# A change to a kernel

A Trainium2 kernel in Tile. Each change is traced through the code before it is run; then its result is given, and at the end why.

## The inputs

From the reference program:

~~~python
D_MODEL = 1024
BATCH = 1
SEQ = 128
DEPTH = 1
DEC_BATCH = 1
DEC_SEQ = 512
PAST_LEN = 128
GRID_W = 64
D_HYENA = 1024
N_HEADS = 16
HEAD_DIM = 64
D_ATTN = N_HEADS * HEAD_DIM
WIN_ROWS_MAX = 8
WIN_COLS = 16
FILTER_EMB = 33
FILTER_BANDS = (FILTER_EMB - 1) // 2
FILTER_HIDDEN = 64
DECAY_TARGET = 1e-2
FAST_DECAY_PCT = 0.3
SLOW_DECAY_PCT = 1.5
MIN_DECAY = math.log(DECAY_TARGET) / SLOW_DECAY_PCT
MAX_DECAY = math.log(DECAY_TARGET) / FAST_DECAY_PCT
DECAY_SHIFT = 0.05
LN_EPS = 1e-5
ALPHA = (2.0 * DEPTH) ** 0.25
BETA = (8.0 * DEPTH) ** -0.25
D_IN = 4 * D_HYENA + 4 * D_ATTN + 2 * D_MODEL
NEG_INF = -1e30
kernel_name = "hyena_natten_gated_deepnorm_step"
_drawn_inputs = setup_inputs
def setup_inputs(seed: int = 0) -> dict:
    key = jax.random.key(seed)
    ks = jax.random.split(key, 24)
    def nrm(k, shape, s):
        return jax.random.normal(k, shape, jnp.float32) * s
    return {
        "x_prompt": nrm(ks[0], (BATCH, SEQ, D_MODEL), 1.0),
        "x_sample": nrm(ks[1], (DEC_BATCH, DEC_SEQ, D_MODEL), 1.0),
        "c": nrm(ks[2], (DEC_BATCH, D_MODEL), 1.0),
        "cache_k": nrm(ks[3], (DEC_BATCH, DEPTH, PAST_LEN, N_HEADS, HEAD_DIM), 1.0),
        "cache_v": nrm(ks[4], (DEC_BATCH, DEPTH, PAST_LEN, N_HEADS, HEAD_DIM), 1.0),
        "c_ctx": nrm(ks[5], (D_MODEL,), 1.0),
        "w_ada": nrm(ks[6], (DEPTH, D_MODEL, 3 * D_MODEL), 0.5 * D_MODEL ** -0.5),
        "b_ada": nrm(ks[7], (DEPTH, 3 * D_MODEL), 0.02),
        "w_in": nrm(ks[8], (DEPTH, D_MODEL, D_IN), D_MODEL ** -0.5),
        "conv_w": nrm(ks[9], (DEPTH, 3, 3 * D_HYENA), 0.5),
        "conv_b": nrm(ks[10], (DEPTH, 3 * D_HYENA), 0.02),
        "filt_w1": nrm(ks[11], (DEPTH, FILTER_EMB, FILTER_HIDDEN), FILTER_EMB ** -0.5),
        "filt_b1": nrm(ks[12], (DEPTH, FILTER_HIDDEN), 0.1),
        "filt_w2": nrm(ks[13], (DEPTH, FILTER_HIDDEN, FILTER_HIDDEN), FILTER_HIDDEN ** -0.5),
        "filt_b2": nrm(ks[14], (DEPTH, FILTER_HIDDEN), 0.1),
        "filt_w3": nrm(ks[15], (DEPTH, FILTER_HIDDEN, 2 * D_HYENA), 0.1 * FILTER_HIDDEN ** -0.5),
        "filt_freq": 1.0 + nrm(ks[16], (DEPTH, 2, FILTER_HIDDEN), 0.1),
        "hyena_d": nrm(ks[17], (DEPTH, D_HYENA), 0.5),
        "rpb": nrm(ks[18], (DEPTH, N_HEADS, 2 * WIN_ROWS_MAX - 1, 2 * WIN_COLS - 1), 0.1),
        "w_bh": nrm(ks[19], (DEPTH, D_HYENA, D_MODEL), BETA * D_HYENA ** -0.5),
        "w_ba": nrm(ks[20], (DEPTH, D_ATTN, D_MODEL), BETA * D_ATTN ** -0.5),
        "w_out": nrm(ks[21], (DEPTH, D_MODEL, D_MODEL), BETA * D_MODEL ** -0.5),
        "ln_g": 1.0 + nrm(ks[22], (DEPTH, D_MODEL), 0.01),
        "ln_b": nrm(ks[23], (DEPTH, D_MODEL), 0.01),
    }
def setup_inputs(seed=0):
    import zlib
    import numpy as np
    out = dict(_drawn_inputs(seed))
    spreads = {}
    factors = {'c': 2.863,
     'cache_k': 8.0,
     'cache_v': 8.0,
     'conv_w': 3.017,
     'conv_b': 8.0,
     'filt_w1': 4.364,
     'filt_b1': 8.0,
     'filt_w2': 4.569,
     'filt_b2': 8.0,
     'filt_w3': 4.2,
     'filt_freq': 8.0,
     'hyena_d': 4.01,
     'rpb': 8.0,
     'w_bh': 3.058,
     'w_ba': 4.928,
     'w_out': 2.879,
     'ln_g': 5.65,
     'ln_b': 5.817}
    for name, (base, spread) in spreads.items():
        noise = np.random.default_rng([zlib.crc32(name.encode()), seed]).standard_normal(out[name].shape)
        drawn = base * np.exp(spread * noise) if base else spread * noise
        out[name] = __import__('jax').numpy.asarray(drawn.astype(out[name].dtype))
    for name, factor in factors.items():
        out[name] = (out[name] * factor).astype(out[name].dtype)
    return out
~~~

## The kernel

This version passes the check below. Parts that the changes do not touch are left out, as marked.

~~~python
import math
from contextlib import ExitStack
import numpy as np
import concourse.bass as bass
import concourse.tile as tile
from concourse import mybir
from concourse._compat import with_exitstack
F32 = mybir.dt.float32
F32R = mybir.dt.float32r
AF = mybir.ActivationFunctionType
ALU = mybir.AluOpType
PSUM = bass.MemoryType.PSUM
D = 1024
LP = 128
LS = 512
NK = 8
NT = 640
HALF = 320
PC = 0
SC = 128
B7, B01 = slice(128, 192), slice(192, 320)
GAP = SC + 1
NG = LP + 1 + LS
ALPHA = 2.0 ** 0.25
LN_EPS = 1e-5
DECAY0 = float(np.float32(1.0) + np.float32(0.05))
BIG = 1e30
T_Q, T_K, T_V, T_GA, T_MH, T_MA, T_BH, T_BA, T_WO = 32, 40, 48, 56, 64, 72, 80, 88, 96
PACKS = (
# ... lines 30 to 33 left out
KP = slice(768, 896)
KWIN = ((0, 320), (64, 448), (320, 704), (448, 768))
TWIN = ((0, 320), (320, 704), (320, 704), (704, 1024))
@with_exitstack
def tile_hyena_natten_step(ctx: ExitStack, tc: tile.TileContext, a, o):
    nc = tc.nc
    P = 128
    def f(ap):
        return ap.bitcast(F32)
    def fr(ap):
        return ap.bitcast(F32R)
    def two(t):
        return t.rearrange("p (a b) -> p a b", a=2)
    pinned = [True]
    last = []
    def load_to(dst, src):
        ins = nc.sync.dma_start(dst, src)
        last[:] = [ins]
        if pinned[0]:
            tc.keep_in_program_order(ins)
    def weave(main, side, n_main, n_side):
        done, taken = 0, 0
        for _ in main:
            done += 1
            while taken * n_main < done * n_side:
                if next(side, StopIteration) is StopIteration:
                    break
                taken += 1
        for _ in side:
            pass
    def now(gen):
        while True:
            try:
                next(gen)
            except StopIteration as end:
                return end.value
    left, right = ctx.enter_context(ExitStack()), ctx.enter_context(ExitStack())
    const = left.enter_context(tc.tile_pool(name="const", bufs=1))
    wp = left.enter_context(tc.tile_pool(name="wp", bufs=2))
    yhp = left.enter_context(tc.tile_pool(name="yhp", bufs=1))
    hp = right.enter_context(tc.tile_pool(name="hp", bufs=1, side="right"))
    ps_mm = ctx.enter_context(tc.tile_pool(name="ps_mm", bufs=4, space=PSUM))
    ps_ax = ctx.enter_context(tc.tile_pool(name="ps_ax", bufs=4, space=PSUM))
    def aux(name):
        return ps_ax.tile([P, 512], F32, tag="aux", name=name)
    def acc(name):
        return ps_mm.tile([P, 512], F32, tag="mm", name=name)
    def split(dst_h, dst_l, src, eng=None):
        hi = nc.scalar.activation(dst_h, src, AF.Copy)
        return hi, (eng or nc.vector).tensor_tensor(dst_l, src, f(dst_h), op=ALU.subtract)
    def row(pool, tag, name, dt=F32, bufs=NK + 1):
        return pool.tile([P, NT], dt, tag=tag, bufs=bufs, name=name)
    out = {"yh": {}}
    dram = ctx.enter_context(tc.tile_pool(name="dram", bufs=1, space=bass.MemoryType.DRAM))
    yh_d, ya_d, mh_d, ma_d = (dram.tile([NK, P, NT], F32, tag=t, name=t) for t in ("yh_d", "ya_d", "mh_d", "ma_d"))
    def load_pack(i):
        pack = const.tile([P, sum(n for _, n in PACKS[i])], F32, tag=f"pack{i}", name=f"pack{i}")
        load_to(pack[:], a[f"pack{i}"])
        c0 = 0
        for name, n in PACKS[i]:
            out[name] = pack[:, c0 : c0 + n]
            c0 += n
    load_pack(0)
    cc, sel = out["cc"], out["sel"]
    bss = const.tile([P, 2, NK], F32, tag="bss", name="bss")
    hH = hp.tile([P, NK, NT], F32R, tag="hH", name="hH")
    hL = hp.tile([P, NK, NT], F32R, tag="hL", name="hL")
    st = const.tile([P, NK, 32], F32, tag="st", name="st")
    early, raws, banks = {}, {}, {}
    def wraw(i):
        raws[i] = wp.tile([P, 1024], F32, tag="raw", name=f"raw{i}")
        load_to(raws[i][:], a["wall"][i])
    def wtile(i, eng=None, dst=None, width=P):
# ... lines 107 to 110 left out
        if dst is None:
            wh = wp.tile([P, 1024], F32R, tag="wh", name=f"wh{i}")
            wl = wp.tile([P, 1024], F32R, tag="wl", bufs=3, name=f"wl{i}")
            dst = [wh[:]], [wl[:]]
        raw, n = raws.pop(i), 1024 // len(dst[0])
# ... lines 116 to 123 left out
        return [[w[c // n][:, c % n : c % n + width] for c in range(0, 1024, width)] for w in dst]
    def mm3(out, lh, ll, rh, rl, start=True, stop=True):
        nc.tensor.matmul(out, lh, rh, start=start, stop=False, skip_group_check=True)
        nc.tensor.matmul(out, lh, rl, start=False, stop=False, skip_group_check=True)
        nc.tensor.matmul(out, ll, rh, start=False, stop=stop, skip_group_check=True)
    def bank(i, ps_pair=None):
        return ps_pair or [acc(f"mm{i}_{hf}") for hf in range(2)]
    def accumulate(ps, w, k, xh, xl, lead=(0, 1, 2)):
        passes = (w[0], xh), (w[0], xl), (w[1], xh)
        for i in lead:
            wt, x = passes[i]
            for hf in range(2):
                nc.tensor.matmul(
                    ps[hf][:, :HALF], wt[k], x[:, hf * HALF : (hf + 1) * HALF],
                    start=(i == 0 and k == 0), stop=(i == lead[2] and k == NK - 1), skip_group_check=True,
                )
    def proj(i, xh=None, xl=None, eng=None):
        if i in banks:
            return banks.pop(i)
        w = wtile(i, eng)
        ps = bank(i)
        for k in range(NK):
            accumulate(ps, w, k, xh[k] if xh else hH[:, k], xl[k] if xl else hL[:, k])
            if k < NK - 1:
                yield
        return ps
    hy = ctx.enter_context(ExitStack())
    hyc = hy.enter_context(tc.tile_pool(name="hyc", bufs=1, side="right"))
    hid = hyc.tile([P, 640], F32R, tag="hid", name="hid")
    hw = hy.enter_context(tc.tile_pool(name="hw", bufs=1, side="right"))
    hwa_stack = ctx.enter_context(ExitStack())
    hwa = hwa_stack.enter_context(tc.tile_pool(name="hwa", bufs=1))
    def temp(tag, name, bufs=1):
        return hw.tile([P, NT], F32, tag=tag, bufs=bufs, name=name)
# ... lines 158 to 160 left out
    MAGIC = 12582912.0
# ... lines 162 to 164 left out
        ps = [aux(f"ps_f{n}{hf}") for hf in range(2)]
# ... lines 166 to 182 left out
    def hidden_layers():
        hf1 = temp("u", "hf1", 4)[:64]
        yield from sin_layer(64, out["fs1"], out["fw1"][:33], out["zemb"], hf1)
        hf2 = temp("minus", "hf2")[:]
        yield from sin_layer(P, out["fs2"], out["fw2"][:64], hf1, hf2)
        nc.scalar.activation(hid[:], hf2, AF.Copy)
        nc.vector.tensor_tensor(hid[64:], hf2[64:], f(hid[64:]), op=ALU.subtract)
    nc.gpsimd.memset(st[:], 0.0)
    def ada(ch, ps, raw):
        load_to(raw, a["wada"][ch])
        for t in range(2):
            for j in range(4):
                kt = 4 * t + j
                nc.tensor.matmul(
                    ps[32 * j : 32 * j + 32, :], st[:, kt, :], raw[:, P * kt : P * kt + P],
                    start=(t == 0), stop=(t == 1), skip_group_check=True, tile_position=(0, 32 * j),
                )
    def prologue():
# ... lines 201 to 206 left out
        def work(items, ps):
            for item in items.split():
                if item[0] == "w":
                    for _ in range(int(item[1:])):
                        nc.tensor.matmul(ps[:, 256:], hid[:, :P], hid[:, :256], start=True, stop=True, skip_group_check=True)
                else:
                    i, j = int(item[0]), int(item[1])
                    accumulate(banks[i], early[i], j, hH[:, j], hL[:, j], lead=(0, 1, 2) if j < 1 else (0, 2, 1))
        def begin(i, dst=None, ps_pair=None):
            early[i] = wtile(i, dst=dst)
            banks[i] = bank(i, ps_pair)
        def step(n):
            for _ in range(n):
                next(filt, None)
        th0 = const.tile([P, 2 * NK], F32, tag="th0", name="th0")
        spare = const.tile([P, 1], F32, tag="spare", name="spare")
# ... lines 223 to 230 left out
        for k in range(NK):
            psa = aux(f"adaT{k}")
            wt = hw.tile([P, 2048], F32, tag="XWFXWFXW"[k], name=f"ada{k}")
# ... lines 234 to 236 left out
            row_ = hwa.tile([P, 2 * P], F32, tag="fb", bufs=2, name=f"row{k}")
# ... lines 238 to 257 left out
            mod = const.tile([P, 2, 2], F32, tag="mod", bufs=4, name=f"mod{k}")
# ... lines 259 to 262 left out
            hx = hwa.tile([P, NT], F32, tag="cv", bufs=2, name=f"hx{k}")
# ... lines 264 to 274 left out
            elif k == 7:
                w9 = hw.tile([P, 2, 1024], F32R, tag="X", name="w9")
                early[9] = wtile(9, dst=([w9[:, 0]], [w9[:, 1]]))
                load_filter(0)
                out["dft"] = hw.tile([P, 2560], F32, tag="F", name="draw")
# ... lines 280 to 284 left out
    dftH = hyc.tile([P, 2, 5, 2, P], F32R, tag="dftH", name="dftH")
    dftL = hyc.tile([P, 2, 5, 2, P], F32R, tag="dftL", name="dftL")
    ndH = hyc.tile([P, 2, P], F32R, tag="ndH", name="ndH")
    ndL = hyc.tile([P, 2, P], F32R, tag="ndL", name="ndL")
    def dft_consts():
        raw = out["dft"]
        for i in range(4):
            cs = slice(i * 640, i * 640 + 640)
            for ins in split(dftH[:].rearrange("p a b c d -> p (a b c d)")[:, cs], dftL[:].rearrange("p a b c d -> p (a b c d)")[:, cs], raw[:, cs]):
                tc.keep_in_program_order(ins)
        for nd, src in ((ndH, dftH), (ndL, dftL)):
            nc.scalar.activation(nd[:], f(src[:, 0, 3]), AF.Copy, scale=-1.0)
    def dft_pair(ps, cls, c_src, s_src):
        for i, (sh, sl) in enumerate((c_src, s_src)):
            mm3(ps[i], dftH[:, 0, cls, i, :], dftL[:, 0, cls, i, :], sh, sl)
    pre = {}
    def load_decay(q, cls):
        pre[q, cls] = hwa.tile([P, 256], F32, tag="dec", bufs=2, name=f"dec{q}_{cls}")
        load_to(pre[q, cls][:], a["decay"][:, q, cls])
    def load_filter(q):
        pre[q] = hwa.tile([P, 512], F32, tag="sd", bufs=2, name=f"w3_{q}")
        load_to(pre[q][:], a["fw3"][:, q])
        load_decay(q, 0)
        load_decay(q, 2)
    def filter_spectrum(q):
# ... lines 310 to 312 left out
        w3h = hwa.tile([P, 512], F32R, tag="w3h", name=f"w3h_{q}")
        w3l = hwa.tile([P, 512], F32R, tag="w3l", name=f"w3l_{q}")
        w3s = hwa.tile([P, 2, 256], F32, tag="fb", bufs=2, name=f"w3s_{q}")
# ... lines 316 to 324 left out
        hyd = out[f"hyd{q}"] = const.tile([P, 2], F32, tag="hyd", bufs=2, name=f"hyd{q}")
        nc.vector.scalar_tensor_tensor(hyd[:], pb0[:, :2], -DECAY0, out["hyd"][:, 2 * q : 2 * q + 2], op0=ALU.mult, op1=ALU.add)
        def src(cls):
# ... lines 328 to 334 left out
            sd = hwa.tile([P, 2, 256], F32, tag="fb", bufs=2, name=f"sd{q}_{cls}")
            nc.vector.tensor_tensor(sd[:], two(ps[:]), dec[:].unsqueeze(1).to_broadcast([P, 2, 256]), op=ALU.mult)
            sh = hw.tile([P, 2, 256], F32R, tag="shl", bufs=4, name=f"sh{q}_{cls}")
            sl = hw.tile([P, 2, 256], F32R, tag="shl", bufs=4, name=f"sl{q}_{cls}")
# ... lines 339 to 342 left out
        x = hw.tile([P, 10, 256], F32, tag="F", name=f"F{q}")
# ... lines 344 to 377 left out
        pp = aux(f"fp{q}")
# ... lines 379 to 381 left out
    N_FILTER = 11
    zss = []
    for i in range(2):
        zs = hwa.tile([P, 644], F32, tag=f"zs{i}", name=f"zs{i}")
# ... lines 386 to 389 left out
    def by_row(t):
        return t.rearrange("p (r b c) -> p r b c", r=8, b=8)
    def from_blocks(t, n):
        return t.rearrange("p (b r c) -> p r b c", b=n, r=8)
    def gapped_product(y, x):
        nc.vector.tensor_tensor(y[:, :LP], y[:, :LP], x[:, :LP], op=ALU.mult)
        xs, yb = by_row(x[:, GAP:NG]), y[:, SC : SC + LS]
        for b0, n, src in ((0, 1, xs[:, :, 7:8]), (1, 7, xs[:, :, 0:7])):
            ys = from_blocks(yb[:, 64 * b0 : 64 * (b0 + n)], n)
            nc.vector.tensor_tensor(ys, ys, src, op=ALU.mult)
    def conv_tile(i, dst):
# ... lines 401 to 407 left out
        nc.scalar.activation(nat[:, :, 0:2], from_blocks(lo[:, B01], 2), AF.Copy)
        nc.scalar.activation(nat[:, :, 2:7], from_blocks(hi[:, :HALF], 5), AF.Copy)
        d = dst[:, :NG]
        nc.scalar.activation(d, zs[:, 1 : 1 + NG], AF.Identity, scale=convw[:, i, 1:2], bias=convw[:, i, 3:4])
        for c in (0, 2):
            nc.vector.scalar_tensor_tensor(d, zs[:, c : c + NG], convw[:, i, c : c + 1], d, op0=ALU.mult, op1=ALU.add)
    CS = (slice(0, HALF), slice(HALF, NT))
    def gate(th, p):
        nc.vector.scalar_tensor_tensor(th, th, 1.0, p[:, :HALF], op0=ALU.add, op1=ALU.mult)
    def gate_tile(i, dst, eng=None):
        ps = yield from proj(i, eng=eng)
        for p, cs in zip(ps, CS):
            nc.scalar.activation(dst[:, cs], p[:, :HALF], AF.Tanh, scale=0.5)
            gate(dst[:, cs], p)
    def quarter_head(q):
        us = []
        out[f"u{q}"] = us
        for i in range(2):
            n = 2 * q + i
            u = hw.tile([P, NG + 1], F32, tag="u", bufs=4, name=f"u{n}")
            x1 = hwa.tile([P, NG + 1], F32, tag="cv", bufs=2, name=f"x1_{n}")
# ... lines 429 to 435 left out
    def gate_conv(n):
        if n in half_done:
            gapped_product(out["yh"][n], out[f"u{n // 2}"][n % 2])
            nc.sync.dma_start(yh_d[n], out["yh"][n][:])
        half_done.add(n)
    def quarter_tail(q):
        yh = out["yh"]
        for i in range(2):
            n = 2 * q + i
            x0 = hwa.tile([P, NG + 1], F32, tag="cv", bufs=2, name=f"x0_{n}")
            yield from conv_tile(16 + n, x0)
            yield
            yh[n] = row(yhp, "yh", f"yh{n}")
            yield from gate_tile(24 + n, yh[n][:], "dma")
            gapped_product(yh[n], x0)
            gate_conv(n)
            yield
    def long_conv(q):
        us, F, ident = out[f"u{q}"], out[f"F{q}"], out["ident"]
        def src(cls):
            ps = aux(f"ut{q}_{cls}")
            for i in range(2):
                s = us[i][:, GAP + cls : NG : 4] if cls < 4 else us[i][:, :LP]
                nc.tensor.transpose(ps[:, i * P : i * P + P], s, ident)
            uh = hw.tile([P, 256], F32R, tag="uhl", bufs=4, name=f"uh{q}_{cls}")
            ul = hw.tile([P, 256], F32R, tag="uhl", bufs=4, name=f"ul{q}_{cls}")
            split(uh[:], ul[:], ps[:, :256])
            return (uh[:], ul[:]), (uh[:], ul[:])
        X = hw.tile([P, 10, 256], F32, tag="X", name=f"X{q}")
        e = hw.tile([P, 4, 256], F32, tag="e", name=f"e_X{q}")
        plus = hw.tile([P, 4, 256], F32, tag="plus", name=f"pl_X{q}")
        minus = hw.tile([P, 4, 256], F32, tag="minus", name=f"mi_X{q}")
        for g in range(2):
            srcs = [src(2 * g), src(2 * g + 1)]
            yield
            pc = aux(f"c{g}_X{q}")
            psn = aux(f"s{g}_X{q}")
            for i in range(2):
                dft_pair((pc[:, 256 * i : 256 * i + 256], psn[:, 256 * i : 256 * i + 256]), 2 * g + i, *srcs[i])
            if g == 0:
                nc.scalar.activation(e[:, 0:2], two(pc[:]), AF.Copy)
                nc.scalar.activation(e[:, 2:4], two(psn[:]), AF.Copy)
            else:
                nc.vector.tensor_tensor(plus[:, 0:2], e[:, 0:2], two(pc[:]), op=ALU.add)
# ... lines 480 to 483 left out
        s4 = src(4)
        pp = aux(f"p_X{q}")
        dft_pair((pp[:, 0:256], pp[:, 256:512]), 4, *s4)
        nc.scalar.activation(X[:, 4:10:5], two(pp[:]), AF.Copy)
        nc.vector.tensor_tensor(X[:, 0:6:5], plus[:, 0:4:2], plus[:, 1:4:2], op=ALU.add)
        nc.vector.tensor_tensor(X[:, 1:7:5], plus[:, 0:4:2], plus[:, 1:4:2], op=ALU.subtract)
# ... lines 490 to 493 left out
        W = hw.tile([P, 10, 256], F32, tag="W", name=f"W{q}")
# ... lines 495 to 499 left out
        R = out[f"R{q}"] = X
# ... lines 501 to 504 left out
    def long_conv_back(q):
        us, ident, hyd, R, W = out[f"u{q}"], out["ident"], out[f"hyd{q}"], out[f"R{q}"], out[f"W{q}"]
        ab = hw.tile([P, 4, 256], F32, tag="plus", name=f"ab{q}")
        gd = hw.tile([P, 4, 256], F32, tag="minus", name=f"gd{q}")
# ... lines 509 to 522 left out
        ye = hw.tile([P, 4, 256], F32, tag="e", name=f"ye{q}")
        yp = hw.tile([P, 256], F32, tag="minus", name=f"yep{q}")
        for g, rs_ in enumerate(((0, 2), (1, 3), (4,))):
            pb = aux(f"yb{q}_{g}")
            dst = ye[:, 2 * g : 2 * g + 2] if g < 2 else yp[:]
            for i, r in enumerate(rs_):
                s = pq[:, r : r + 6 : 5] if r < 4 else R[:, 4:10:5]
                ph = hw.tile([P, 2, 256], F32R, tag="shl", bufs=4, name=f"ph{q}_{r}")
                pl = hw.tile([P, 2, 256], F32R, tag="shl", bufs=4, name=f"pl{q}_{r}")
                split(ph[:], pl[:], s)
                for c in range(2):
# ... lines 534 to 536 left out
                    )
            nc.scalar.activation(dst, two(pb[:]) if g < 2 else pb[:, :256], AF.Copy)
            yield
        outp = aux(f"yp{q}")
        for i in range(2):
            nc.tensor.transpose(outp[:, i * P : i * P + P], yp[:, i * P : i * P + P], ident)
        for i in range(2):
            up = us[i][:, :LP]
# ... lines 545 to 547 left out
        for i in range(2):
            n = 2 * q + i
            oy = aux(f"y{n}")
            for j, r in enumerate((0, 2, 1, 3)):
                nc.tensor.transpose(oy[:, r * P : r * P + P], ye[:, j, i * P : i * P + P], ident)
            uv = us[i][:, GAP:NG].rearrange("p (m r) -> p r m", r=4)
            nc.vector.scalar_tensor_tensor(
# ... lines 555 to 558 left out
    N_CONV, N_BACK = 10, 9
    def braid(x, y):
        gens = [x, y]
        while gens:
            for g in list(gens):
                if next(g, StopIteration) is StopIteration:
                    gens.remove(g)
                else:
                    yield
    def chain(*gens):
        for g in gens:
            yield from g
    with tc.manual_schedule(engines={mybir.EngineType.PE, mybir.EngineType.DVE, mybir.EngineType.Activation}):
        prologue()
    tc.keep_in_program_order(last[0])
    head = quarter_head(0)
    next(head)
    dft_consts()
    weave(head, filter_spectrum(0), 2 + NK, N_FILTER)
    pinned[0] = False
    for q in range(3):
        weave(chain(quarter_head(q + 1), quarter_tail(q)), chain(long_conv(q), braid(long_conv_back(q), filter_spectrum(q + 1))),
              8 * NK, N_CONV + N_BACK + N_FILTER)
    ident = out["ident"]
    def rows(h):
        return slice(64 * h, 64 * h + 64)
    def blk(b, n):
        return slice(LP + 64 * b, LP + 64 * (b + n))
    PS_ = slice(PC, PC + LP)
    SLOT = dict(q=NT, ql=NT, k=896, kl=896, v=5 * 256)
    def slot(j, tag, name, dt=F32):
        pool = out["slots_l" if j % 2 == 0 else "slots_q" if tag[0] == "q" else "slots_r"]
        return pool.tile([P, SLOT[tag]], dt, tag=tag, name=name)
    def whole(t):
        return t
    def heads_of(t):
        return two(t)[:, :, :P]
    def q_half(j, hf, src):
        if f"q{j}" not in out:
            out[f"q{j}"], out[f"ql{j}"] = [slot(j, t, f"{t}{j}", F32R) for t in ("q", "ql")]
        q, ql = out[f"q{j}"], out[f"ql{j}"]
        parts = (
            ((slice(256, 576), slice(0, HALF)),) if hf else
            ((slice(0, 128), slice(0, 128)), (slice(128, 256), slice(192, 320)), (slice(576, NT), B7))
        )
        for cs, ss in parts:
            nc.scalar.activation(q[:, cs], src[:, ss], AF.Copy, scale=-0.125)
        for cs, ss in parts:
            nc.vector.scalar_tensor_tensor(ql[:, cs], src[:, ss], -0.125, f(q[:, cs]), op0=ALU.mult, op1=ALU.subtract)
    def queries(j):
        for hf, p in enumerate((yield from proj(T_Q + j))):
            q_half(j, hf, p[:, :HALF])
        yield
    def cached_keys(j):
        raw = out[f"ck{j}"] = const.tile([P, 196], F32, tag="pack1", name=f"ck{j}")[:, :P]
        load_to(raw, a["ck"][j])
    def k_half(j, hf, src, psum=True):
        if f"k{j}" not in out:
            out[f"k{j}"], out[f"kl{j}"] = [slot(j, t, f"{t}{j}", F32R) for t in ("k", "kl")]
        k, kl = out[f"k{j}"], out[f"kl{j}"]
        parts = (
            ((slice(128, 192), whole, src[:, :64]), (slice(320, 832), heads_of, two(src[:, 64:HALF]))) if hf else
            ((slice(704, 768), whole, src[:, B7]), (slice(0, 128), whole, src[:, B01]), (KP, whole, src[:, PS_]))
        )
        for cs, shape, x in parts:
            nc.scalar.activation(shape(k[:, cs]), x, AF.Copy)
        if not hf:
            kp = src[:, PS_]
            if psum:
                kp = const.tile([P, P], F32, tag="kp", name=f"kp{j}")[:]
                nc.scalar.activation(kp, src[:, PS_], AF.Copy)
            nc.sync.dma_start(o["new_kT"][j], kp)
        for cs, shape, x in parts:
            nc.vector.tensor_tensor(shape(kl[:, cs]), x, f(shape(k[:, cs])), op=ALU.subtract)
        if not hf:
            raw = out[f"ck{j}"]
            nc.scalar.activation(heads_of(k[:, 192:704]), raw.unsqueeze(1).to_broadcast([P, 2, P]), AF.Copy)
            for cs in (slice(192, 320), slice(448, 576)):
                nc.vector.tensor_tensor(kl[:, cs], raw, f(k[:, cs]), op=ALU.subtract)
    def keys(j):
        cached_keys(j)
        for hf, p in enumerate((yield from proj(T_K + j))):
            k_half(j, hf, p[:, :HALF])
        yield
    def values(m):
        w = [wtile(T_V + 2 * m + i, width=256) for i in range(2)]
        ps = [acc(f"v{m}_{i}") for i in range(2)]
        v = slot(m, "v", f"v{m}")
        out[f"v{m}"] = v
        def passes(k):
            wh, wl = w[k // 4][0][k % 4], w[k // 4][1][k % 4]
            return ((hH, wh, k == 0, False), (hL, wh, False, False), (hH, wl, False, k == NK - 1))
        for half in range(2):
            ks = range(4 * half, 4 * half + 4)
            for k in ks:
                for x, wk, first, last in passes(k):
                    for t in range(4):
                        nc.tensor.matmul(
                            ps[t // 2][:, t % 2 * 256 : t % 2 * 256 + 256], x[:, k, P * t : P * t + P], wk,
                            start=first and t % 2 == 0, stop=last, skip_group_check=True,
                        )
                yield
            if half:
                for i in range(2):
                    nc.scalar.activation(v[:, 512 * i : 512 * i + 512], ps[i][:], AF.Copy)
            else:
                pe = acc(f"ve{m}")
            for k in ks:
                for x, wk, first, last in passes(k):
                    nc.tensor.matmul(pe[:, :256], x[:, k, P * 4 :], wk, start=first, stop=last, skip_group_check=True)
            yield
        nc.scalar.activation(v[:, 1024:], pe[:, :256], AF.Copy)
        nc.sync.dma_start(o["new_v"][:, m * 256 : m * 256 + 256], v[:, :256])
        yield
    N_VALUES = 11
    def hand_over():
        yield from quarter_tail(3)
        hwa_stack.close()
        out["slots_l"] = left.enter_context(tc.tile_pool(name="slots_l", bufs=1))
        out["slots_q"] = left.enter_context(tc.tile_pool(name="slots_q", bufs=1))
        yield from chain(queries(0), keys(0), values(0), gate_a(0), queries(1))
        out["slots_r"] = left.enter_context(tc.tile_pool(name="slots_r", bufs=1))
        yield from chain(keys(1), values(1))
    tail = ctx.enter_context(ExitStack())
    ac = ctx.enter_context(ExitStack())
    tms, edges, biases = [], {}, {}
    def attention_setup():
        nonlocal at, mask, sp, tp
        hy.close()
        sp = ac.enter_context(tc.tile_pool(name="sp", bufs=1, side="right"))
        tp = left.enter_context(tc.tile_pool(name="tp", bufs=1))
        at = ac.enter_context(tc.tile_pool(name="at", bufs=1, side="right"))
        mask = at.tile([P, 640], F32, tag="mask", name="mask")
        load_to(mask[:], a["mask"])
        for i in range(4):
            tm = at.tile([P, 1024], F32, tag=f"tm{i}", name=f"tm{i}")
# ... lines 695 to 698 left out
        for b, c in ((0, 0), (3, 320)):
            for h in range(2):
                edges[b, h] = at.tile([P, 384], F32, tag=f"edge{b}{h}", name=f"edge{b}{h}")
                nc.gpsimd.memset(edges[b, h][:, c : c + 64], 0.0)
        yield
    at = mask = sp = tp = None
    def bias_tile(hd):
        tb = at.tile([P, 256], F32, tag="tb", bufs=2, name=f"tb{hd}")
        load_to(tb[:], a["rpbT"][hd])
        tm = tms[hd % 4]
        ins = nc.gpsimd.tensor_tensor(tm[:, :192], mask[:, :192], tb[:, 64:], op=ALU.subtract)
        if hd > 1:
            tc.keep_in_program_order(ins)
        nc.gpsimd.tensor_tensor(two(tm[:, 320:832])[:, :, :P], two(mask[:, 192:448]), two(tb[:]), op=ALU.subtract)
        nc.gpsimd.tensor_tensor(tm[:, 832:], mask[:, 448:], tb[:, :192], op=ALU.subtract)
        return tm
    def score(dst, j, qs, ks):
        q, ql, k, kl = (out[f"{t}{j}"] for t in ("q", "ql", "k", "kl"))
        for i, (x, y) in enumerate(((q, k), (ql, k), (q, kl))):
            for h in range(2):
                nc.tensor.matmul(dst[h], x[rows(h), qs], y[rows(h), ks], start=i == 0, stop=i == 2, skip_group_check=True)
    def scores(j, b, s):
        lo, hi = KWIN[b]
        score([t[:, : hi - lo] for t in s], j, blk(2 * b, 2), slice(lo, hi))
    LIVE = (slice(64, 384), slice(0, 384), slice(0, 384), slice(0, 320))
    def probs(j, b, s, tm):
        lo, hi = TWIN[b]
        res = []
        for h in range(2):
            p = edges[b, h] if b in (0, 3) else at.tile([P, 384], F32, tag="p", bufs=5, name=f"p{j}_{h}_{b}")
            pv = p[:, LIVE[b]]
            sm = at.tile([P, 3], F32, tag="sm", bufs=8, name=f"sm{j}_{h}_{b}")
            ins = nc.vector.tensor_tensor_reduce(
                pv, s[h][:, : hi - lo], tm[h][:, lo:hi], 1.0, 3.0e38, ALU.add, ALU.min, accum_out=sm[:, 0:1]
            )
            if j < 2 and h == 0:
# ... lines 735 to 740 left out
    CHUNKS = (
# ... lines 742 to 744 left out
        ((4, 128), (1, 256), (None, 0)),
    )
    def transposed(j, b, ps):
        res = []
        for h in range(2):
            pt = aux(f"pt{j}_{h}_{b}")
            for i, (_, c) in enumerate(CHUNKS[b]):
                nc.tensor.transpose(pt[:, i * P : i * P + P], ps[h][:, c : c + P], ident)
            ptS = at.tile([P, 384], F32, tag="pts", bufs=5, name=f"pts{j}_{h}_{b}")
            nc.scalar.activation(ptS[:], pt[:, :384], AF.Copy)
            res.append(ptS)
        return res
    def pvm(dst, lhs, rhs, start, stop):
        nc.tensor.matmul(dst, lhs, rhs, start=start, stop=stop, skip_group_check=True)
    head = {}
    def block_scores(n, s):
        j, b = divmod(n, 4)
        if b == 0:
            cv = at.tile([P, P], F32, tag="cacheV", bufs=2, name=f"cv{j}")
            load_to(cv[:], a["cv"][:, j * P : j * P + P])
            head[j] = dict(cv=cv, tm=biases.pop(j))
            score([t[:, 384:512] for t in s], j, slice(0, LP), KP)
        scores(j, b, s)
    def block_probs(n, s):
        j, b = divmod(n, 4)
        st_ = head[j]
        if b == 0:
            pp = st_["pp"] = at.tile([P, 2, P], F32, tag="p", bufs=5, name=f"pp{j}")
            sm = at.tile([P, 3, 2], F32, tag="smp", bufs=2, name=f"smp{j}")
            for h in range(2):
                nc.vector.tensor_reduce(sm[:, 0, h : h + 1], s[h][:, 384:512], axis=mybir.AxisListType.X, op=ALU.min)
                nc.scalar.activation(
                    pp[:, h], s[h][:, 384:512], AF.Exp, scale=-1.0, bias=sm[:, 0, h : h + 1], accum_out=sm[:, 1, h : h + 1]
                )
        st_[b] = probs(j, b, s, st_["tm"])
        if b == 0:
            nc.vector.reciprocal(sm[:, 2], sm[:, 1])
            for h in range(2):
                nc.gpsimd.tensor_scalar_mul(pp[:, h], pp[:, h], sm[:, 2, h : h + 1])
        if b == 1 and j + 1 < NK:
            biases[j + 1] = [bias_tile(2 * j + 2 + h) for h in range(2)]
    def val(j, t, h):
        c = 256 * t + P * (j % 2) + 64 * h
        return out[f"v{j // 2}"][:, c : c + 64]
    def gated(j, o_, *spans):
        yo = tp.tile([P, P], F32, tag="yo", bufs=3, name=f"yo{j}")
        c0 = 0
        for cols in spans:
            n = cols.stop - cols.start
            nc.vector.tensor_tensor(yo[:, c0 : c0 + n], out[f"sg{j}"][:, cols], o_[:, c0 : c0 + n], op=ALU.mult)
            (nc.scalar if j == 7 else nc.sync).dma_start(ya_d[j][:, cols], yo[:, c0 : c0 + n])
            c0 += n
    def block_values(n, o_):
        j, b = divmod(n, 4)
        for i, (t, _) in enumerate(CHUNKS[b]):
            for h in range(2):
                lhs = head[j]["cv"][:, rows(h)] if t is None else val(j, t, h)
                pvm(o_[rows(h)], lhs, head[j]["t", b][h][:, i * P : i * P + P], i == 0, i == 2)
        gated(j, o_, *((slice(192 + P * b, 320 + P * b),) if b < 3 else (slice(576, NT), B7)))
    def prompt_values(j, o_):
        for h in range(2):
            pvm(o_[rows(h)], val(j, 0, h), head[j]["ptp"][:, h * P : h * P + P], True, True)
        gated(j, o_, PS_)
    def tiled(i):
        ns = [n for n in (2 * i, 2 * i + 1) if n < 4 * NK]
        ss = {n: [aux(f"s{n}_{h}") for h in range(2)] for n in ns} or {0: [aux(f"ov{i}_{h}") for h in range(2)]}
        spare = [t[:, 384:] for n, pair in ss.items() if n % 4 or not ns for t in pair]
        for n in ns:
            block_scores(n, ss[n])
        for n in (2 * i - 4, 2 * i - 3):
            if n >= 0:
                block_values(n, spare.pop(0))
        j, b = divmod(2 * i - 4, 4)
        if b == 2 and j >= 0:
            if not spare:
                spare.append(aux(f"op{j}")[:, 384:])
            prompt_values(j, spare.pop(0))
            del head[j]
        for n in ns:
            block_probs(n, ss[n])
    def turned(i):
        for n in (2 * i - 2, 2 * i - 1):
            j, b = divmod(n, 4)
            st_ = head[j]
            if b == 0:
                pt = aux(f"ptp{j}")
                for h in range(2):
                    nc.tensor.transpose(pt[:, h * P : h * P + P], st_["pp"][:, h], ident)
                ptp = st_["ptp"] = at.tile([P, 2 * P], F32, tag="pts", bufs=5, name=f"ptsp{j}")
                nc.scalar.activation(ptp[:], pt[:, : 2 * P], AF.Copy)
            st_["t", b] = transposed(j, b, st_[b])
    def attend(j):
        for i in range(2 * j, 2 * j + 2 if j < 7 else 2 * j + 4):
            tiled(i)
            yield
            if 0 < i < 17:
                turned(i)
                yield
    N_ATT = 4
    def gate_a(j):
        out[f"sg{j}"] = sg = at.tile([P, NT], F32, tag="sg", bufs=2, name=f"sg{j}") if j else row(yhp, "yh", "sg0")
        yield from gate_tile(T_GA + j, sg[:])
        yield
    SUMS = ("t1", "t3", "t2", "t4")
    tok = {t: [[], []] for t in SUMS}
    def token_sums(r):
        def part(t, i, j):
            return f(t[:, 4 * i + 2 * r : 4 * i + 2 * r + 2, CS[j]])
        def step(dst, i, j, sign):
            for t in (hH, hL):
                nc.vector.tensor_tensor(dst, dst, part(t, i, j), op=ALU.add if sign > 0 else ALU.subtract)
        t1, t2 = (two(row(sp, "s", f"ts{r}{i}", bufs=2)[:]) for i in range(2))
        def keep(name, t):
            pools = [(yhp, "yh", NK + 1)] * 8 if r == 0 else [(tp, "tr", 4)] * 4 + [(sp, "tr", 3)] * 3 + [(yhp, "yh", NK + 1)]
            for i in range(2):
                pool, tag, bufs = pools[2 * SUMS.index(name) + i]
                tok[name][i].append(row(pool, tag, f"{name}_{r}{i}", F32R, bufs))
            split(two(tok[name][0][r][:]), two(tok[name][1][r][:]), t)
# ... lines 863 to 881 left out
    def operand(name):
        if name in tok:
            return lambda i, k: tok[name][i][k // 2][:, HALF * (k % 2) : HALF * (k % 2) + HALF]
        i0, j = int(name[1]) - 1, int(name[2]) - 1
        return lambda i, k: (hH, hL)[i][:, 4 * i0 + k, CS[j]]
    ORDER = ("b11", "t2", "t3", "t1", "b21", "t4", "b22")
    RING = ("wh", "wl", "wl", "wh", "wl")
    def pair_tile(i0, i1, use):
# ... lines 890 to 896 left out
        def wsum(j, x, y, op, dst=None):
            src[j] = dst if dst is not None else row(sp, "s", f"s{j}_{i0}", bufs=2)[:, :512]
            nc.vector.tensor_tensor(src[j], x, y, op=op)
        def prep(j):
            if j > 6:
                return
            wb[j] = wp.tile([P, 2, 512], F32R, tag=RING[j % 5], bufs=2 if RING[j % 5] == "wh" else 3, name=f"wb{i0}_{j}")
            split(wb[j][:, 0], wb[j][:, 1], src[j])
        def halfrow(tag, bufs, name):
            return sp.tile([P, 384], F32, tag=tag, bufs=bufs, name=f"{name}{i0}")[:, :HALF]
# ... lines 907 to 914 left out
        ps = {}
        for j in range(7):
# ... lines 917 to 919 left out
            for k in range(4):
                wh, wl = (wb[j][:, i, P * k : P * k + P] for i in range(2))
                for i, (wk, xi) in enumerate(((wh, 0), (wh, 1), (wl, 0))):
                    nc.tensor.matmul(
                        dst, wk, x(xi, k), start=j < 4 and k == 0 and i == 0, stop=k == 3 and i == 2, skip_group_check=True,
                    )
                if k == 1:
                    yield
            if j == 0:
                u = halfrow("u", 1, "u")
                nc.scalar.activation(u, dst, AF.Copy)
            elif j == 1:
                nc.vector.tensor_tensor(u, dst, u, op=ALU.add)
# ... lines 933 to 942 left out
    def queries_keys(j):
        cached_keys(j)
        return pair_tile(T_Q + j, T_K + j, lambda i, hf, src: k_half(j, hf, src, False) if i else q_half(j, hf, src))
    def gates_a(j):
        def use(i, hf, src):
            if (i, hf) == (1, 1):
                for n in (j, j + 1):
                    out[f"sg{n}"] = at.tile([P, NT], F32, tag="sg", bufs=2, name=f"sg{n}")
            sg = out[f"sg{j + i}"][:, CS[hf]]
            nc.scalar.activation(sg, src, AF.Tanh, scale=0.5)
            gate(sg, src)
        return pair_tile(T_GA + j, T_GA + j + 1, use)
    def mix(m):
        t0, dst = (T_MH, mh_d) if m < 4 else (T_MA, ma_d)
        n0 = 2 * (m % 4)
        def use(i, hf, src):
            th = sp.tile([P, 384], F32, tag="c", bufs=4, name=f"th{m}")[:, :HALF] if hf == i == 0 else src
            nc.scalar.activation(th, src, AF.Tanh, scale=0.5)
            nc.scalar.dma_start(dst[n0 + i][:, CS[hf]], th)
        return pair_tile(t0 + n0, t0 + n0 + 1, use)
    N_PAIR = 14
    def alongside(main, side, begin):
        for i, _ in enumerate(main):
            if i >= begin and i % 2 == 0:
                next(side, None)
            yield
        for _ in side:
            pass
    weave(hand_over(), chain(long_conv(3), long_conv_back(3), attention_setup()), 6 * NK + N_VALUES, N_CONV + N_BACK + 1)
    def yh_home(i):
        if i < 4:
            return slot(0, ("q", "ql", "k", "kl")[i], f"yhs{i}", F32R)[:, :NT]
        return row(yhp, "yh", f"yhs{i}", F32R)[:] if i < 13 else row(tp, "tr", f"yhs{i}", F32R, 4)[:]
    yhH, yhL, yraw = [], [], {}
    def yh_raw(n):
        if n not in (4, 5):
            if n % 2 == 0:
                out["stage"] = slot(0, "v", f"yhraw{n}")
            yraw[n] = out["stage"][:, NT * (n % 2) : NT * (n % 2) + NT]
        else:
            yraw[n] = slot(1, ("q", "ql")[n % 2], f"yhraw{n}")[:]
        load_to(yraw[n], yh_d[n])
    def yh_split(n):
        yhH.append(yh_home(2 * n))
        yhL.append(yh_home(2 * n + 1))
        split(yhH[n], yhL[n], yraw[n])
    def last_pair(main):
        for i, _ in enumerate(main):
            if i == 0:
                for n in range(2):
                    yh_raw(n)
                    yh_split(n)
            elif i == 5:
                wraw(T_BH)
                yh_raw(2)
                yh_raw(3)
                wraw(T_BH + 1)
            yield
    def mains(j):
        if j < 2:
            return (alongside(chain(gate_a(j + 1), queries(j + 2), keys(j + 2)), token_sums(j), 8),), 3 * NK
        return {
            2: ((mix(0), queries_keys(4)), 2 * N_PAIR),
            3: ((mix(1), values(2), gates_a(3)), N_VALUES + 2 * N_PAIR),
            4: ((queries_keys(5), mix(2), queries_keys(6)), 3 * N_PAIR),
            5: ((mix(3), values(3), gates_a(5)), N_VALUES + 2 * N_PAIR),
            6: ((queries_keys(7), mix(4), gate_a(7)), NK + 2 * N_PAIR),
            7: ((mix(5), mix(6), last_pair(mix(7))), 3 * N_PAIR),
        }[j]
# ... lines 1012 to 1015 left out
    ac.close()
    pinned[0] = True
    for n in range(4, 6):
        yh_raw(n)
# ... lines 1020 to 1023 left out
    mp = tail.enter_context(tc.tile_pool(name="mp", bufs=1, side="right"))
    lp = left.enter_context(tc.tile_pool(name="lp", bufs=1))
    yaHs, yaLs = (hp.tile([P, NK, NT], F32R, tag=t, name=f"ya_{t}") for t in ("hH", "hL"))
    yaH, yaL = ([t[:, n] for n in range(NK)] for t in (yaHs, yaLs))
    gbc = lp.tile([P, 2, D], F32, tag="gbc", name="gbc")
    def gate_rows():
        for k in range(NK):
            raw = slot(k % 2, "v", f"gate{k}")[:, :D]
            load_to(raw, a["wgate"][k])
            for c in range(2):
                s_ = st[:, k, c : c + 1]
                if k == 0:
                    nc.vector.tensor_scalar_mul(gbc[:, c], raw, s_)
                else:
                    nc.vector.scalar_tensor_tensor(gbc[:, c], raw, s_, gbc[:, c], op0=ALU.mult, op1=ALU.add)
            yield
    wo = {}
    def out_weight(k):
        raw = wp.tile([P, D], F32, tag="raw", name=f"wo{k}")
        load_to(raw[:], a["wall"][T_WO + k])
        if k < 4:
            wh, wl = (lp.tile([P, D], F32R, tag=f"{t}{k}", name=f"{t}{k}")[:] for t in ("woh", "wol"))
        else:
            if k < 6:
                wh = slot(k - 4, "v", f"woh{k}", F32R)[:, :D]
            else:
                wh = wp.tile([P, D], F32R, tag="wh", name=f"woh{k}")[:]
            if k == 5:
                wl = wp.tile([P, D], F32R, tag="raw", name="wol5")[:]
            else:
                wl = wp.tile([P, D], F32R, tag="wl", bufs=3, name=f"wol{k}")[:]
        wo[k] = wh, wl
        split(wh, wl, raw[:])
    def mixed(src, n, tag, bufs):
        th = row(mp, tag, f"{tag}{n}", bufs=bufs)
        load_to(th[:], src[n])
        return th
# ... lines 1061 to 1063 left out
        ps = now(proj(T_BH + n, yhH, yhL))
# ... lines 1065 to 1069 left out
        raw = slot(1, ("q", "ql")[n % 2], f"yaraw{n}")
# ... lines 1071 to 1074 left out
    eps = lp.tile([P, 1], F32, tag="eps", name="eps")
    nc.gpsimd.memset(eps[:], LN_EPS)
    def gate_bias():
        quarter = lp.tile([P, 1], F32R, tag="quarter", name="quarter")
        nc.scalar.activation(quarter[:], eps[:], AF.Copy, scale=0.0, bias=0.25)
        b0 = wp.tile([P, D], F32, tag="raw", name="b0")
        load_to(b0[:], a["rows"][0:1].to_broadcast([P, D]))
        for c in range(2):
            for c0, n in ((0, 384), (384, 384), (768, 256)):
                cs = slice(c0, c0 + n)
                gt = out["slots_r"].tile([P, 2, 384], F32R, tag="kl" if (c0 // 384 + c) % 2 else "k", name="gt")
                gh, gl = gt[:, 0, :n], gt[:, 1, :n]
                split(gh, gl, gbc[:, c, cs])
                pg = aux(f"gb{c}{c0}")
                for i, g in enumerate((gh, gl)):
                    nc.tensor.matmul(pg[:, :n], quarter[:].to_broadcast([P, P]), g, start=i == 0, stop=i == 1)
                nc.vector.scalar_tensor_tensor(gbc[:, c, cs], b0[:, cs], 0.25, pg[:, :n], op0=ALU.mult, op1=ALU.add)
    for n in range(NK):
        ps = now(proj(T_BA + n, yaH, yaL))
# ... lines 1094 to 1108 left out
    fin = ctx.enter_context(tc.tile_pool(name="fin", bufs=1, side="right"))
    bc = fin.tile([P, 2, D], F32, tag="bc", name="bc")
    def out_tile(t, split_cols):
        c0 = PC if t == 0 else SC + (t - 1) * P
        if split_cols:
            po = [aux(f"out{t}_{i}") for i in range(len(split_cols))]
            parts = [[(po[i][:, : n], c, n)] for i, (c, n) in enumerate(split_cols)]
        else:
            parts = [[(acc(f"out{t}_{hf}")[:], hf * 512, 512) for hf in range(2)]]
        for part in parts:
            for k in (0, 1, 2, 3, 4, 6, 7, 5):
                wh, wl = wo[k]
                for m, w, first, last in ((mH, wh, True, False), (mH, wl, False, False), (mL, wh, False, True)):
                    for dst, c, n in part:
                        ins = nc.tensor.matmul(
                            dst, m[k][:, c0 : c0 + P], w[:, c : c + n],
                            start=(first and k == 0), stop=(last and k == 5), skip_group_check=True,
                        )
                        if split_cols and first and k == 0:
                            tc.keep_in_program_order(ins)
        return [x for part in parts for x in part]
    def norm_tile(t, ps, last):
        x = fin.tile([P, D], F32, tag="x", bufs=2, name=f"x{t}")
        load_to(x[:], a["xB"][t])
        r = fin.tile([P, D], F32, tag="r", bufs=2, name=f"r{t}")
        st6 = fin.tile([P, 3, 6], F32, tag="st6", bufs=2, name=f"st6_{t}")
        g = gbc[:, 0 if t == 0 else 1]
        for i, (src, c, n) in enumerate(ps):
            h = slice(c, c + n)
            nc.vector.tensor_tensor(r[:, h], g[:, h], src, op=ALU.mult)
            nc.vector.scalar_tensor_tensor(r[:, h], x[:, h], ALPHA, r[:, h], op0=ALU.mult, op1=ALU.add)
            nc.vector.bn_stats(st6[:, i], r[:, h])
        mv = fin.tile([P, 5], F32, tag="mv", bufs=2, name=f"mv{t}")
        nc.vector.bn_aggr(mv[:, 0:2], st6[:, : len(ps)])
        nc.scalar.activation(mv[:, 2:3], mv[:, 1:2], AF.Sqrt, bias=eps[:])
        nc.vector.tensor_scalar_mul(mv[:, 3:4], mv[:, 0:1], -1.0)
# ... lines 1145 to 1164 left out
        ps = out_tile(t, ((0, 512), (512, 256), (768, 256)) if t == 4 else ())
# ... lines 1166 to 1209 left out
def _linspace(start, stop, n):
    f32 = np.float32
    step = np.arange(n - 1, dtype=f32) / f32(n - 1)
    out = f32(start) * (f32(1) - step) + f32(stop) * step
    return np.concatenate([out, [f32(stop)]]).astype(f32)
def _to_blocks(t):
    return np.roll(t.reshape(8, 8, 8, 1024).transpose(1, 0, 2, 3), 1, axis=0).reshape(512, 1024)
def _from_blocks(t):
    return np.roll(t.reshape(8, 8, 8, 1024), -1, axis=0).transpose(1, 0, 2, 3).reshape(1, 512, 1024)
# ... lines 1219 to 1221 left out
    def ktiles(w):
        n = w.shape[1] // 128
        return w.reshape(8, 128, n, 128).transpose(2, 1, 0, 3).reshape(n, 128, 1024)
# ... lines 1225 to 1244 left out
        rows=np.stack([b_ada[2048:], g["ln_g"][0], g["ln_b"][0]]),
# ... lines 1246 to 1251 left out
def _packed(arrays):
    for i, parts in enumerate(PACKS):
        pack, c0 = np.zeros((128, sum(n for _, n in parts)), np.float32), 0
        for name, n in parts:
            v = arrays.pop(name)
            pack[: v.shape[0], c0 : c0 + n] = v.reshape(v.shape[0], n)
            c0 += n
        arrays[f"pack{i}"] = pack
    return arrays
_OUTS = dict(y=(5, 128, 1024), new_kT=(8, 128, 128), new_v=(128, 1024))
def kernel(**inputs):
# ... lines 1263 to 1266 left out
    a = {n: nc.dram_tensor(n, v.shape, mybir.dt.from_np(v.dtype), kind="ExternalInput").ap() for n, v in arrays.items()}
    o = {n: nc.dram_tensor(n, s, F32, kind="ExternalOutput").ap() for n, s in _OUTS.items()}
# ... lines 1269 to 1278 left out
~~~

## The check

Each version is built for the chip and then run in the instruction-level simulator with its race detector on. The run must end, and the outputs must be finite and agree with the reference within bounds. A version can fail by a data race, a semaphore race, a deadlock, NaN or inf, wrong values, a read of memory that it has not written, or a refusal by the build. The simulator fills memory that was never written with NaN and refuses most reads of bytes that still belong to an earlier tile. Tile gives a tile its slot at its first write; tiles of one tag take their slots in the order in which the code first writes them, while other ready work may be reordered; a deadlock over slots is found when the kernel is built.

## Change 1, to the kernel above

~~~diff
--- before.py
+++ after.py
@@ -748,10 +748,12 @@
         res = []
         for h in range(2):
             pt = aux(f"pt{j}_{h}_{b}")
-            for i, (_, c) in enumerate(CHUNKS[b]):
-                nc.tensor.transpose(pt[:, i * P : i * P + P], ps[h][:, c : c + P], ident)
-            ptS = at.tile([P, 384], F32, tag="pts", bufs=5, name=f"pts{j}_{h}_{b}")
-            nc.scalar.activation(ptS[:], pt[:, :384], AF.Copy)
+            parts = [ps[h][:, c : c + P] for _, c in CHUNKS[b]] + ([head[j]["pp"][:, h]] if b == 0 else [])
+            n = P * len(parts)
+            for i, x in enumerate(parts):
+                nc.tensor.transpose(pt[:, i * P : i * P + P], x, ident)
+            ptS = at.tile([P, 384 if b % 2 else 512], F32, tag=f"pts{b % 2}", bufs=2, name=f"pts{j}_{h}_{b}")
+            nc.scalar.activation(ptS[:, :n], pt[:, :n], AF.Copy)
             res.append(ptS)
         return res
     def pvm(dst, lhs, rhs, start, stop):
@@ -803,7 +805,7 @@
         gated(j, o_, *((slice(192 + P * b, 320 + P * b),) if b < 3 else (slice(576, NT), B7)))
     def prompt_values(j, o_):
         for h in range(2):
-            pvm(o_[rows(h)], val(j, 0, h), head[j]["ptp"][:, h * P : h * P + P], True, True)
+            pvm(o_[rows(h)], val(j, 0, h), head[j]["t", 0][h][:, 384:], True, True)
         gated(j, o_, PS_)
     def tiled(i):
         ns = [n for n in (2 * i, 2 * i + 1) if n < 4 * NK]
@@ -826,12 +828,6 @@
         for n in (2 * i - 2, 2 * i - 1):
             j, b = divmod(n, 4)
             st_ = head[j]
-            if b == 0:
-                pt = aux(f"ptp{j}")
-                for h in range(2):
-                    nc.tensor.transpose(pt[:, h * P : h * P + P], st_["pp"][:, h], ident)
-                ptp = st_["ptp"] = at.tile([P, 2 * P], F32, tag="pts", bufs=5, name=f"ptsp{j}")
-                nc.scalar.activation(ptp[:], pt[:, : 2 * P], AF.Copy)
             st_["t", b] = transposed(j, b, st_[b])
     def attend(j):
         for i in range(2 * j, 2 * j + 2 if j < 7 else 2 * j + 4):
~~~

### Trace

1. The hunks in order:
 - `transposed`: for b == 0 a fourth source, `head[j]["pp"][:, h]`, joins the three chunks in PSUM tile `pt` (tag "aux", 4 bufs). The SBUF copy moves from tag "pts" (5 bufs, 384 columns) to "pts0" (b even, 512 columns, 2 bufs) or "pts1" (b odd, 384 columns, 2 bufs). The copy is `n` columns wide.
 - `prompt_values`: the moving operand becomes `head[j]["t", 0][h][:, 384:]` instead of `head[j]["ptp"]`.
 - `turned`: the separate `ptp` PSUM tile, its two transposes, its "pts" tile and its copy go away.

2. Shapes. `block_values` stops at `i == 2`, so each printed use of CHUNKS has three entries. For b = 0, `parts` has four entries and n = 512, so the last transpose writes `pt[:, 384:512]`. That fills exactly the 512 fp32 columns of one 2 KiB bank. For b = 1, 2, 3, n = 384. The copy for b = 2 leaves columns 384:512 unwritten. Does anything read them? `block_values` reads `i * P : i * P + P` with i ≤ 2, and `prompt_values` names only `["t", 0]`. No read of unwritten bytes arises.

3. Operands. `pp[:, h]` is a [128, 128] F32 SBUF view, as are the `ps[h][:, c : c + P]` slices. The transpose output is the F32 PSUM tile. `val(j, 0, h)` is [128, 64] and `[:, 384:]` of a 512-wide tile is [128, 128], so the output `o_[rows(h)]` is [64, 128] as before. Legal.

4. Is `head[j]` still present, and is `pp` final, when `transposed(j, 0, ...)` reads it? `block_scores` for n = 4j creates `head[j]` in tiled(2j); `block_probs` writes `pp` with Exp and then scales it through `nc.gpsimd.tensor_scalar_mul`. The transpose comes in turned(2j+1), later in the code, and `del head[j]` happens in tiled(2j+3). Tile tracks the write-to-read dependency. Closed.

5. Space. Before: 5 × 384 × 4 = 7680 bytes per partition. After: 2 × 2048 + 2 × 1536 = 7168 bytes. It shrinks.

6. Lifetimes of the new tags, run for j = 0:
 - turned(1): n = 0, 1. Writes pts0_0_0, pts0_1_0 (both "pts0" slots) and two "pts1" tiles for b = 1.
 - tiled(2): `block_values(0)` and `block_values(1)` read them. `divmod(0, 4)` gives b = 0, so no `prompt_values`. The two b = 1 tiles are now finished; the two b = 0 tiles are not.
 - turned(2): n = 2, 3. `transposed(0, 2, ...)` asks for two more "pts0" tiles.
 - tiled(3): `block_values(2)`, `block_values(3)`, then `b == 2`, so `prompt_values(0, ...)` reads `head[0]["t", 0][h][:, 384:]`, for both h.
 
 So both b = 0 tiles have their last read in tiled(3), while both b = 2 tiles need their slots for writes that stand earlier, in turned(2). The old ring of 5 held `ptp` plus four others: after tiled(2) only `ptp` was live, leaving four free slots for b = 2 and b = 3. The new pts0 ring leaves zero.

7. Could the scheduler move `prompt_values` ahead of the blocked copies? Among other things, that needs the target bank. In tiled(3), ns = (6, 7); both have n % 4 nonzero, so `spare` is s6_0, s6_1, s7_0, s7_1 at columns 384 up. The pops give `block_values(2)` → s6_0, `block_values(3)` → s6_1, `prompt_values(0)` → s7_0. The prompt matmuls need s7_0 to own an aux slot.

8. Aux tiles in code order: pt0_0_2, pt0_1_2, pt0_0_3, pt0_1_3, s6_0, s6_1, s7_0, s7_1, on four slots. The copies out of pt0_0_2 and pt0_1_2 target the blocked pts0 tiles, so two aux slots stay held. The b = 3 copies go to "pts1", whose slots are free, so they can run and hand their two aux slots to s6_0 and s6_1. s7_0 then needs one of four:
 - pt0_0_2 or pt0_1_2: released only after a copy into pts0.
 - s6_0: hosts `block_values(2)`, which reads `head[0]["t", 2]`, a pts0 tile not yet written.
 - s6_1: hosts `block_values(3)`, reading only pts1 tiles and v. Its matmuls might be moved forward.

9. That last exit needs care. s6_1 is released only after `gated(0, ...)` of block 3 reads it. That call writes `yo = tp.tile([P, P], F32, tag="yo", bufs=3, ...)`. The earlier yo tile in the code belongs to `block_values(2)`, and its first write is a multiply reading s6_0 after the blocked PV matmuls. Tiles of one tag are first written in code order, so block 3's yo cannot be written before block 2's. s6_1 therefore stays held and s7_0 never gets a slot.

10. The cycle is closed: the pts0 b = 2 copy waits for release of the b = 0 tiles; that waits for `prompt_values(0)`; that waits for s7_0; and every aux slot waits, directly or through yo order, for the pts0 b = 2 copy. Lines inside `probs` are left out, but they can only add work before the release of the score tiles; they cannot supply a slot.

11. Middle and last trips. For j = 3, turned(8) writes the b = 2 tiles and tiled(9) holds `prompt_values(3)`: the same pattern. For j = 7, tiled(17) has empty ns and uses `ov17` tiles, but the pattern at j = 0 comes first.

12. Weighing: shapes, operands, written bytes and space all hold. The fault is the "pts0" ring of 2, whose b = 0 tiles now live past the first write of the b = 2 tiles, with no reordering that frees one. It does not depend on timing, and slot waits of this kind are found when the kernel is built. The forecast is a slot deadlock in the first head pair.

Verdict before the run: it deadlocks (chance of passing: 3 in 100).

### Result

The version deadlocked.

~~~text
DeadlockException: Deadlock detected!
Tile cv2_5339 (needed by I-5340, InstDMACopy from kernel.py::50) is waiting for a slot of tag 'cacheV' of pool 'at' (bufs=2); all of that tag's slots are held by cv0_4528, cv1_4887.
Tile ck4_5294 (needed by I-5295, InstDMACopy from kernel.py::50) is waiting for a slot of tag 'pack1' of pool 'const' (bufs=1); all of that tag's slots are held by ck3_5176.
Tile k3_5272 (needed by I-5283, InstActivation from kernel.py::635) is waiting for a slot of tag 'k' of pool 'slots_r' (bufs=1); all of that tag's slots are held by k1_4349.
Tile pts0_0_2_5006 (needed by I-5007, InstActivation from kernel.py::756) is waiting for a slot of tag 'pts0' of pool 'at' (bufs=2); all of that tag's slots are held by pts0_0_0_4725, pts0_1_0_4732.
Tile tb8_5907 (needed by I-5908, InstDMACopy from kernel.py::50) is waiting for a slot of tag 'tb' of pool 'at' (bufs=2); all of that tag's slots are held by tb6_5408, tb7_5413.
Tile wb64_0_5310 (needed by I-5311, InstActivation from kernel.py::82) is waiting for a slot of tag 'wh' of pool 'wp' (bufs=2); all of that tag's slots are held by wh35_5038, wh43_5180.
Tile raw36_5548 (needed by I-5549, InstDMACopy from kernel.py::50) is waiting for a slot of tag 'raw' of pool 'wp' (bufs=2); all of that tag's slots are held by raw64_5302, raw65_5304.
Tile s7_0_5085 (needed by I-5093, InstMatmult from kernel.py::719) is waiting for a slot of tag 'aux' of pool 'ps_ax' (bufs=4); all of that tag's slots are held by pt0_0_2_5002, pt0_1_2_5008, s6_0_5083, s6_1_5084.
Tile t4_11_5291 (needed by I-5293, InstTensorTensor from kernel.py::83) is waiting for a slot of tag 'yh' of pool 'yhp' (bufs=9); all of that tag's slots are held by sg0_4161, t1_00_4716, t1_01_4717, t2_00_4822, t2_01_4823, t3_00_4792, t3_01_4793, t4_00_4864, t4_01_4865.
Tile s1_64_5308 (needed by I-5309, InstTensorTensor from kernel.py::895) is waiting for a slot of tag 's' of pool 'sp' (bufs=2); all of that tag's slots are held by s2_64_5306, ts11_5051.
[cut]
~~~

## Trying a fix

Steps 6 to 10 found this fault: pts0_0_2_5006 waits because pts0_0_0_4725 and pts0_1_0_4732 await `prompt_values(0)`, whose s7_0_5085 waits for an aux slot. The prompt read must precede turned(2); moving it into tiled(2) keeps both rings at two.

~~~diff
--- before.py
+++ after.py
@@ -817,12 +817,12 @@
             if n >= 0:
                 block_values(n, spare.pop(0))
-        j, b = divmod(2 * i - 4, 4)
-        if b == 2 and j >= 0:
-            if not spare:
-                spare.append(aux(f"op{j}")[:, 384:])
-            prompt_values(j, spare.pop(0))
-            del head[j]
         for n in ns:
             block_probs(n, ss[n])
+        j, b = divmod(2 * i - 4, 4)
+        if j >= 0:
+            if b == 0:
+                prompt_values(j, aux(f"op{j}")[:, 384:])
+            else:
+                del head[j]
     def turned(i):
         for n in (2 * i - 2, 2 * i - 1):
~~~

Both b = 0 tiles now have their last read in tiled(2j+2), before turned(2j+2) writes the b = 2 tiles. The new risk is a fifth aux tile, `op{j}`, beside four score tiles. It follows `block_probs`, so their reads can free a slot first, even if left-out lines in `probs` pin order. The yo ring of 3 frees each tile after its DMA. SBUF space does not grow, so a pass is likely. Chance of passing: 90 in 100.

The patched version passed the check.

The run confirms that reading the prompt columns in tiled(2j+2) closes the slot fault; the patched version was not run on a chip. It cures the fault, keeping the merged copy and both rings of two. It gives up the spare score columns for the prompt product: heads 0 to 6 each take an extra `op{j}` tile.

## Why change 1 failed

The deciding rule comes from the stated check: Tile gives a slot at the first write, and tiles of one tag are first written in code order. A ring therefore has to hold every tile whose last read stands after the next first writes, unless that read can be scheduled ahead of those writes; here it could not. Before the change, `ptp` was its own tile in a ring of five, so its late read still left four slots for b = 2 and b = 3.

On a chip. The build stops while the instructions are being ordered, so no program exists and nothing reaches a chip.

The trace in hindsight. Step 6 decided it, and steps 7 to 9 closed the cycle. Recounted: 7680 and 7168 bytes, spare order s6_0, s6_1, s7_0, and `divmod` for tiled(3), turned(8), tiled(9) and tiled(17) all hold. One detail of step 8 is false: `block_values(3)` does not read only pts1 tiles and v, because the `(None, 0)` entry of `CHUNKS[3]` makes it read `head[j]["cv"]` too. The slip does not touch the cycle, since `cv0` was loaded for block 0 and holds its slot. Step 10 rested on unseen lines of `probs` ("they can only add work"); the message settles that doubt as to the holders, and the patched version passes with those lines unchanged. The message shows `s6_1` held, but its printed part names no `yo` wait.

To carry over. When a change folds a late-read value into a tile of another ring, find the last read of that tile and count the same-tag first writes that stand before it. Then check whether the late reader's own destination slot waits on those writes.
